# A change to a kernel

A Trainium2 kernel in raw Bass. Each change is traced through the code before it is run; then its result is given, and at the end why.

## The inputs

From the reference program:

~~~python
D_MODEL = 1024
BATCH = 1
SEQ = 512
DEPTH = 2
PLE_DIM = 256
HEAD_DIM = 64
SB_WIDTH = D_MODEL // 4
SB_HEADS = SB_WIDTH // HEAD_DIM
MLA_WIDTH = D_MODEL // 2
MLA_HEADS = MLA_WIDTH // HEAD_DIM
MLA_NOPE_DIM = 64
MLA_ROPE_DIM = 32
MLA_V_DIM = HEAD_DIM
MLA_Q_RANK = 384
MLA_KV_RANK = 256
CONV_WIDTH = D_MODEL // 4
CONV_K = 3
MIX_WIDTH = SB_WIDTH + MLA_WIDTH + CONV_WIDTH
IN_SIZES = (SB_WIDTH, SB_WIDTH, SB_WIDTH,
            MLA_Q_RANK, MLA_KV_RANK, MLA_ROPE_DIM,
            CONV_WIDTH, CONV_WIDTH, CONV_WIDTH)
IN_WIDTH = sum(IN_SIZES)
D_FF = 2816
Q_BLOCK = 128
ROPE_BASE = 10000.0
EPS = 1e-6
NEG_INF = -1e30
DEPTH_2 = 1
POOL_WINDOWS = (2, 4, 8, 16)
POOL_GROUPS = len(POOL_WINDOWS)
POOL_WIDTH = D_MODEL // 2
POOL_GROUP_DIM = POOL_WIDTH // POOL_GROUPS
RNN_WIDTH = D_MODEL
RNN_HEADS = 16
RNN_HEAD_DIM = RNN_WIDTH // RNN_HEADS
RNN_CONV = 4
LRU_C = 8.0
D_FF_2 = 3 * D_MODEL
FFN_CONV = 3
N_BRANCH = 2
RMS_EPS = 1e-6
IN_POOL = POOL_WIDTH
def setup_inputs(seed=0):
    out = dict(first_inputs(seed))
    for name, value in second_inputs(seed + 1).items():
        if name != "x":
            out[name + "_2"] = value
    return out
def setup_inputs(seed=0):
    import zlib
    import numpy as np
    out = dict(_drawn_inputs(seed))
    spreads = {}
    factors = {'g_mla_q': 7.43,
     'g_mla_kv': 4.621,
     'g_ffn2_post': 2.736,
     'g_ple_pre': 3.691,
     'g_mix_post_2': 2.882,
     'pool_scale_2': 3.359,
     'b_rg_gates_2': 50.554,
     'g_ffn_post_2': 3.14,
     'ffn_conv_b_2': 8.0,
     'g_ple_gate_2': 8.0,
     'g_ple_post_2': 6.029,
     'conv_b_2': 3.296}
    for name, (base, spread) in spreads.items():
        noise = np.random.default_rng([zlib.crc32(name.encode()), seed]).standard_normal(out[name].shape)
        drawn = base * np.exp(spread * noise) if base else spread * noise
        out[name] = __import__('jax').numpy.asarray(drawn.astype(out[name].dtype))
    for name, factor in factors.items():
        out[name] = (out[name] * factor).astype(out[name].dtype)
    return out
~~~

## The kernel

This version passes the check below. Parts that the changes do not touch are left out, as marked.

~~~python
from contextlib import ExitStack
import numpy as np
import concourse.bass as bass
from concourse import mybir
F32 = mybir.dt.float32
F32R = mybir.dt.float32r
BF16 = mybir.dt.bfloat16
I32 = mybir.dt.int32
ACT = mybir.ActivationFunctionType
ALU = mybir.AluOpType
AXX = mybir.AxisListType.X
P = 128
T = 512
TC = T // P
# ... lines 15 to 24 left out
SB_HEADS = 4
HD = 64
MLA_HEADS = 8
ROPE = 32
# ... lines 29 to 36 left out
KB = 1024
# ... lines 38 to 41 left out
    def done(self, *events):
        self.count += self.step
        for event in events:
            assert self.table.get(event, self.count) == self.count, event
            self.table[event] = self.count
        return self.handle, self.step
    def at(self, *event):
        return self.handle, self.table[event] if self.counted else 1
# ... lines 50 to 70 left out
class Weights:
    def __init__(self, a):
        self.a, self.units, self.place = a, [], {}
        for s, kind in enumerate(STAGES):
# ... lines 75 to 102 left out
    def mix(self, s):
        l = layer_of(s)
        for no, (col, width) in enumerate(((512, 512), (1024, 512), (1440, 512), (1952, 256), (0, 512))):
# ... lines 106 to 125 left out
    def mix2(self, s):
        for no, col in enumerate((512, 1024, 0, 1536, 2048, 2560, 3072, 3584, 4096)):
# ... lines 128 to 144 left out
        return [self[s, name, k] for k in range(count - 4, count)]
    def tiles(self):
        own = {u: NSPLIT + i for s in range(len(STAGES)) for i, u in enumerate(self.held(s))}
        own.update({u: 2 * NSPLIT + i for s in (4, 8) for i, u in enumerate(self.first(s)[:2])})
        tile, before, last, ring = [], [], {}, 0
        for u in range(len(self.units)):
            t = own.get(u, ring % NSPLIT)
            ring += u not in own
            tile.append(t)
            before.append(last.get(t))
            last[t] = u
        return tile, before
    def size(self, u):
        return sum(shape[0] * shape[1] for _, shape in self.units[u])
def build_program(nc, a, out):
# ... lines 160 to 166 stand in the diff
            assert cursor[0] <= nc.sbuf_usable_end, (cursor[0], nc.sbuf_usable_end)
            return start
        def at(name, shape, dt, offset):
            return nc.alloc_sbuf_tensor_at(name, shape, dt, offset=int(offset))
        def sb(name, shape, dt=F32):
            size = 4
            for n in shape[1:]:
                size *= n
            return at(name, shape, dt, take(size))
        X = sb("X", [P, DC, T])
        halves_at = cursor[0]
        HH = sb("HH", [P, DC, T], F32R)
        HL = sb("HL", [P, DC, T], F32R)
        hid_at = take(96 * KB)
        raw = [sb(f"raw{i}", [P, UNIT]) for i in range(NRAW)]
        WH = [sb(f"WH{i}", [P, UNIT], F32R) for i in range(NSPLIT)]
        WL = [sb(f"WL{i}", [P, UNIT], F32R) for i in range(NSPLIT)]
        R = sb("R", [P, T])
        RP = sb("RP", [P, T])
        g_at = cursor[0]
        G = [sb(f"G{i}", [P, T]) for i in range(2)]
        U = [sb(f"U{i}", [P, T]) for i in range(2)]
        posi = at("posi", [P, T], I32, g_at)
        ang, turns = U
        rope_at = take(4 * KB)
        consts_at = cursor[0]
        consts = sb("consts", [P, CONSTS])
        round_ones = at("round_ones", [P, P], F32R, consts_at + 4 * 5 * P)
        par = sb("par", [P, 2 * 75 + 92 + 120])
        first_gains = sb("first_gains", [P, DC])
        eps = sb("eps", [P, 1])
        tiny = sb("tiny", [P, 1])
        first_means = sb("first_means", [P, 16])
# ... lines 200 to 205 stand in the diff
        ntri = consts[:, 3 * P:4 * P]
        mask01 = consts[:, 4 * P:5 * P]
        rot = consts[:, 7 * P:8 * P]
        inv_count = consts[:, 8 * P + 1:8 * P + 17]
        four_rows, four_turned = (consts[:, 8 * P + 17 + i * ROPE:8 * P + 17 + (i + 1) * ROPE] for i in range(2))
        inv = consts[:, 8 * P:8 * P + 1]
        ident16, mask_sb, mask_mla = masks[:, 0, :], masks[:, 1, :], masks[:, 2, :]
        cosT = at("cosT", [P, T], F32, rope_at)
        sinT = at("sinT", [P, T], F32, rope_at + 2 * KB)
        def hid_tile(name, shape, kb, dt=F32):
            return at(name, shape, dt, hid_at + kb * KB)
        HIDH = hid_tile("HIDH", [P, 24, T], 0, F32R)
        HIDL = hid_tile("HIDL", [P, 24, T], 48, F32R)
        Y = hid_tile("Y", [P, DC, T], 0)
        raw += [hid_tile(f"first_raw{i}", [P, UNIT], 28 + 4 * i) for i in range(FIRST)]
        QS = hid_tile("QS", [P, 2, T], 0)
        KS = hid_tile("KS", [P, 2, T], 4)
        VS = hid_tile("VS", [P, TC, 256], 8)
        QM = hid_tile("QM", [P, MLA_HEADS, T], 12)
        KM = hid_tile("KM", [P, MLA_HEADS, T], 28)
        VF = hid_tile("VF", [P, 2, T], 28)
        VM = hid_tile("VM", [P, TC, 512], 44)
        KR = hid_tile("KR", [P, T], 52)
        CQ = hid_tile("CQ", [P, 5, T], 54)
        CH = hid_tile("CH", [P, 5, T], 64, F32R)
        CL = hid_tile("CL", [P, 5, T], 74, F32R)
        CS = hid_tile("CS", [P, 5, T], 64)
        CV = hid_tile("CV", [P, 6, T], 84)
        QR = hid_tile("QR", [P, 2, T], 84)
# ... lines 235 to 242 stand in the diff
        WR = hid_tile("WR", [P, DC, ROPE], 74)
        PTOK = hid_tile("PTOK", [P, 2, T], 44)
        PTL = hid_tile("PTL", [P, 2, T], 44, F32R)
        PTH = hid_tile("PTH", [P, 2, T], 92, F32R)
        PTOK2 = hid_tile("PTOK2", [P, 2, T], 48)
        PTL2 = hid_tile("PTL2", [P, 2, T], 48, F32R)
        PTH2 = hid_tile("PTH2", [P, 2, T], 76, F32R)
        SQC = hid_tile("SQC", [P, 4, HALF], 44)
        E = hid_tile("E", [P, DC, T], 28)
        SQY = [hid_tile(f"SQY{i}", [P, HALF], 24 + i) for i in range(2)]
        SQX = [U[1], hid_tile("SQX", [P, T], 26)]
        XSH = hid_tile("XSH", [P, T], 26, F32R)
        XSL = at("XSL", [P, T], F32R, g_at + 6 * KB)
        SQ_WIDE = [hid_tile(f"SQ_WIDE{i}", [P, T], 24 + 2 * i) for i in range(2)]
        TOTAL_Y = [U[0][:, h * HALF:(h + 1) * HALF] for h in range(2)]
        TOTAL_X = [TZ[:, h, :] for h in range(2)]
        ES = hid_tile("ES", [P, DC, T], 80)
        for i, kb in enumerate((16, 52, 60, 68, 76, 84)):
# ... lines 261 to 265 left out
        UP = hid_tile("UP", [P, TC, T], 32)
        UPL = hid_tile("UPL", [P, TC, T], 32, F32R)
# ... lines 268 to 272 left out
        PH = hid_tile("PH", [P, TC, T], 88, F32R)
        gate_blocks = hid_tile("gate_blocks", [P, DC, P], 88)
        pw = at("pw", [P, TC, P], F32, rope_at)
        lam = at("lam", [P, 3, 8], F32, rope_at + 2 * KB)
        CG = [at(f"CG{j}", [P, T], F32, rope_at + 2 * KB * j) for j in range(2)]
        banks = ctx.enter_context(nc.psum_tensor("banks", [P, DC, T], F32))
        ps = [banks[:, i, :] for i in range(DC)]
# ... lines 280 to 282 left out
        pe = sem("s_tensor")
        act = sem("s_scalar")
        vec = sem("s_vector")
# ... lines 286 to 343 left out
        y_place = {q: i for i, q in enumerate(y_order)}
# ... lines 345 to 359 left out
        def split_high(e, u):
# ... lines 361 to 363 left out
            e.activation(WH[tile_of[u]][:, 0:n], raw[raw_of(u)][:, 0:n], ACT.Copy).then_inc(*high.done((u,)))
        def split_low(e, u):
            n = W.size(u)
            e.wait_ge(*high.at(u))
            e.tensor_tensor(WL[tile_of[u]][:, 0:n], raw[raw_of(u)][:, 0:n], WH[tile_of[u]][:, 0:n].bitcast(F32),
                            ALU.subtract).then_inc(*low.done((u,)))
# ... lines 370 to 378 left out
        ROUNDS = SB_HEADS // 2 * TC
        STEPS = MLA_HEADS // 2 * TC
        def half_rows(h):
            return slice(h * HD, h * HD + HD)
        def key_tile(r):
            return TC - 1 - r % TC
# ... lines 385 to 390 left out
        def sb_weights(p):
            return SW if p else SW_FIRST[:, :, 2:2 + TC, :]
        def sync_program(e):
            for u, parts in enumerate(W.units):
# ... lines 395 to 419 left out
        def sync_between(e, u):
# ... lines 421 to 423 left out
            if u == W[0, "down", 6]:
                e.wait_ge(*vec.at("hidden_low", 0, FF // P - 1))
                e.dma_start(posi[:], a["positions"].to_broadcast([P, T])).then_inc(*pos_in.done(("positions",)))
            for s in (1, 5):
                if u == W[s, "key"]:
                    e.wait_ge(*vec.at("k_rope", s))
                    e.wait_ge(*vec.at("v_turned", s, 1))
                    e.dma_start(KM[rows32, :, :], KR[rows32, :].unsqueeze(1).to_broadcast([ROPE, MLA_HEADS, T])
# ... lines 432 to 456 left out
        def sync_store(e):
# ... lines 458 to 460 left out
            for h, c in enumerate(LAST_COLUMNS):
# ... lines 462 to 464 left out
        def trio(e, o, wh, wl, ah, al, start, stop, skip=False):
            e.matmul(o, wh, ah, start=start, stop=False, skip_group_check=skip)
            e.matmul(o, wl, ah, start=False, stop=False, skip_group_check=skip)
            return e.matmul(o, wh, al, start=False, stop=stop, skip_group_check=skip)
# ... lines 469 to 472 left out
        def tensor_warm(e):
            e.wait_ge(*vec.at("zeros"))
            for i in (0, 2):
                e.matmul(ps[i][:].rearrange("p (i c) -> p i c", c=P), masks[:, 0, :],
                         masks[:, 0, :].unsqueeze(1).to_broadcast([P, TC, P]), start=True, stop=False)
# ... lines 478 to 481 left out
        def tensor_program(e):
            tensor_warm(e)
            for s, kind in enumerate(STAGES):
# ... lines 485 to 516 left out
        def tensor_group(e, s, name, units, cols, banks, free, after={}, early=None):
            for kp, u in enumerate(units):
                wh, wl = high_of(u), low_of(u)
                e.wait_ge(*low.at(u))
                for i, bank in enumerate(banks):
# ... lines 522 to 532 left out
                    events = ([(name, s, i)] if kp == 3 else []) + ([("unit", u)] if i == len(banks) - 1 else [])
# ... lines 534 to 565 left out
        def tensor_first_group(e, s, name, cols, free):
# ... lines 567 to 570 left out
            for h in range(2):
                for kp, u in enumerate(units):
# ... lines 573 to 601 left out
        def tensor_first_rows(e, units, operand, ready, free, banks=range(DC)):
            for k, u in enumerate(units[:-NSPLIT]):
# ... lines 604 to 606 left out
                for b in banks if k == 0 else range(DC):
# ... lines 608 to 631 left out
        def tensor_last_rows(e, s, units, operand, ready, free, banks=range(DC)):
            tensor_first_rows(e, units, operand, ready, free, banks)
# ... lines 634 to 703 left out
        def tensor_ple(e, s):
# ... lines 705 to 718 left out
            for kp, u in enumerate(units):
# ... lines 720 to 731 left out
        def tensor_last(e, s):
            tensor_first_gates(e, s)
            units = [W[s, "gate", 1, kp] for kp in range(4)]
            for i in range(4):
                b = 4 + i
                e.wait_ge(*{6: act.at("embedding_scale"), 7: act.at("x_scale", s)}.get(b, act.at("embedding", s, b)))
                for h, columns in enumerate(LAST_COLUMNS if i == 3 else (slice(0, T),)):
# ... lines 739 to 741 left out
                    for kp, u in enumerate(units):
# ... lines 743 to 756 left out
        def tensor_mix(e, s):
            def in_group(no, cols, banks, free, after={}, early=None):
                tensor_group(e, s, f"in{no}", [W[s, "in", no, kp] for kp in range(4)], cols, banks, free, after, early)
# ... lines 760 to 768 left out
            def turn_values():
                for j in range(2):
                    e.wait_ge(*vec.at("in", s, 0, j))
                    e.wait_ge(*vec.at("in", s, 1, j))
                    for t in range(TC):
# ... lines 774 to 794 left out
            free += [[act.at("sb_weights", s, ROUNDS - 1)]] * 2 + [[vec.at("mixed_low", s, 5)], [vec.at("mixed_low", s, 1)]]
# ... lines 796 to 798 left out
        def tensor_attention(e, s):
# ... lines 800 to 847 left out
            def score(t):
                q, i = t // TC, t % TC
# ... lines 850 to 862 left out
            def turn(t):
                i = t % TC
# ... lines 865 to 871 left out
            def values(bank, vals, head, weights, *event):
                for j in range(TC):
                    for h in range(2):
                        rest = slice(j * P, T)
                        target, source = ps[bank][half_rows(h), rest], weights(h, j)
                        if len(source.shape) == 3:
                            target = target.rearrange("p (i c) -> p i c", c=P)
                        last = e.matmul(target, vals[:, j, (head + h) * HD:(head + h + 1) * HD], source, start=j == 0,
                                        stop=j == TC - 1)
                last.then_inc(*pe.done(event))
            def lat_values(q):
# ... lines 883 to 886 left out
                values(6, VM, 2 * q, lambda h, j: turned[:, j + 1:TC + 1, j, :] if h else
                       turned[:, j, j:TC, :].rearrange("p i c -> p (i c)"), "lat_values", s, q)
            def sb_values(p):
                e.wait_ge(*act.at("sb_weights", s, 4 * p + 3))
                e.wait_ge(*(vec.at("mixed_low", s, 0) if p else act.at("value", s, 3)))
                values(7, VS, 2 * p, lambda h, j: sb_weights(p)[:, h, j, j * P:T], "sb_values", s, p)
            def logits(r):
                p, j = r // TC, key_tile(r)
                if r:
                    e.wait_ge(*act.at("sb_weights", s, r - 1))
                else:
                    e.wait_ge(*act.at("latent_scale", s, 1))
                    e.wait_ge(*vec.at("in", s, 4, 3))
                for h in range(2):
                    rr = half_rows(h)
                    last = e.matmul(ps[4 + h][:, j * P:T], KS[rr, p, j * P:(j + 1) * P], QS[rr, p, j * P:T],
                                    start=True, stop=True)
# ... lines 904 to 917 stand in the diff
                last.then_inc(*pe.done(("sb_sum", s, r)))
            q_rope(0)
            logits(0)
            q_rope(1)
            q_nope(0)
            after_sum(0)
            rotated(0)
            logits(1)
            rotated(1)
            q_nope(1)
            q_nope(2)
            after_sum(1)
            key(0)
            logits(2)
# ... lines 932 to 987 left out
        def tensor_mix2(e, s):
            def in_group(no, banks, free, after={}, early=None):
                tensor_group(e, s, f"in{no}", [W[s, "in", no, kp] for kp in range(4)], wide, banks, free, after, early)
# ... lines 991 to 1024 left out
            for k, u in enumerate(units):
# ... lines 1026 to 1051 left out
        def scalar_x_sum_high(e, s):
            e.wait_ge(*vec.at("x_sum", s))
            e.activation(two(XSH), TZ[:, :, part(0)], ACT.Copy).then_inc(*act.done(("x_sum_high", s)))
# ... lines 1055 to 1069 left out
        def scalar_products(e, s, h, n):
            e.wait_ge(*pe.at("y", s, h, n))
            scalar_y_square(e, s, h, n, ps[n][:, part(h)])
            e.activation(Y[:, n, part(h)], ps[n][:, part(h)], ACT.Copy, scale=post_gain(s, n)).then_inc(*act.done(
# ... lines 1074 to 1077 left out
        def scalar_high(e, s, h, m):
            e.wait_ge(*vec.at("x", s, h, m))
            for n in (2 * m, 2 * m + 1):
                e.activation(HH[:, n, part(h)], X[:, n, part(h)], ACT.Copy, scale=pre_gain(s, n)).then_inc(*act.done(
# ... lines 1082 to 1129 left out
        def scalar_embeddings(e, s, *banks):
            for b in banks:
                e.wait_ge(*pe.at("embedding", s, b))
                e.activation(E[:, b, :], ps[b][:], ACT.Copy).then_inc(*act.done(("embedding", s, b)))
# ... lines 1134 to 1137 left out
        def scalar_program(e):
            scalar_start(e)
            for s, kind in enumerate(STAGES):
# ... lines 1141 to 1164 left out
                if u:
                    scalar_x_square(e, 0, 0, u - 1)
            scalar_x_square(e, 0, 0, 3)
            for m in range(4):
                scalar_x_square(e, 0, 1, m)
            scalar_masks(e)
        def scalar_first_high(e, u, c, *event):
            e.activation(WH[tile_of[u]][:, c], raw[raw_of(u)][:, c], ACT.Copy).then_inc(*high.done(event))
        def scalar_first_input(e, n, columns, *halves):
            e.activation(HH[:, n, columns], X[:, n, columns], ACT.Copy, scale=pre_gain(0, n)).then_inc(*act.done(
                *[("h_high", 0, h, n) for h in halves]))
        def scalar_masks(e):
            e.wait_ge(*consts_in.at("consts"))
            e.wait_ge(*pe.at("warm"))
            for i, c0 in enumerate((0, 5 * P, 6 * P)):
# ... lines 1180 to 1185 stand in the diff
                e.activation(table[:], table[:], ACT.Sin).then_inc(*act.done((name,)))
        def scalar_ffn(e, s):
            n_groups = groups(s)
            second = s > 8
            for g in range(n_groups):
                ahead = ([W[s, "gu", g + 1, kp] for kp in range(4)] if g < n_groups - 1 else
                         [W[s, "down", k] for k in range(4)])
                if g == 1 and s in (2, 6):
                    scalar_tokens(e, s + 1, PTOK)
                for kp in range(3):
                    if g == 0 and kp == 1:
                        scalar_x_sum_high(e, s)
                    if g == 0 and kp == 2:
                        scalar_x_scale(e, s)
                    split_high(e, ahead[kp])
# ... lines 1201 to 1208 left out
                for j in range(2):
                    e.wait_ge(*vec.at("hidden", s, 2 * g + j))
                    e.activation(HIDH[:, 2 * g + j, :], U[j][:], ACT.Copy).then_inc(*act.done(
# ... lines 1212 to 1219 left out
        def scalar_tokens(e, s, tokens):
# ... lines 1221 to 1223 left out
            e.activation(token_high(s)[:], tokens[:], ACT.Copy).then_inc(*act.done(("tokens_high", s)))
# ... lines 1225 to 1281 left out
        def scalar_last(e, s):
# ... lines 1283 to 1290 left out
            for n in range(DC):
                for h, columns in enumerate(LAST_COLUMNS if n == DC - 1 else (slice(0, T),)):
                    scalar_sigmoid(e, s, n, columns, ("gate", s, h, n) if n > 3 else ("gate", s, n))
        def scalar_mix(e, s):
# ... lines 1295 to 1314 left out
            for c in range(5):
                e.wait_ge(*vec.at("latent_normed", s, c))
                e.activation(CH[:, c, :], CQ[:, c, :], ACT.Copy).then_inc(*act.done(("latent_high", s, c)))
# ... lines 1318 to 1324 left out
        def scalar_attention(e, s):
            def conv_high(j):
                e.wait_ge(*vec.at("conv", s, j))
                e.activation(HH[:, 6 + j, :], CV[:, 4 + j, :], ACT.Copy).then_inc(*act.done(("conv_high", s, j)))
            def q_rope(i):
                e.wait_ge(*vec.at("conv_low", s, 1))
                e.wait_ge(*pe.at("q_rope", s, i))
                e.activation(QR[:, i, :], ps[6 + i][:], ACT.Copy, scale=QK ** -0.5).then_inc(*act.done(
                    ("q_rope", s, i)))
            def q_nope(b):
                e.wait_ge(*pe.at("q_nope", s, b))
                for q in range(2):
                    e.activation(QM[0:HD, 2 * b + q, :], ps[b][q * HD:(q + 1) * HD, :], ACT.Copy,
                                 scale=QK ** -0.5).then_inc(*act.done(("q_nope", s, b) if q else ("q_nope", s, b, 0)))
            def key(n):
                e.wait_ge(*pe.at("key", s, n))
                for q in range(2):
                    e.activation(KM[0:HD, 2 * n + q, :], ps[key_bank(n)][q * HD:(q + 1) * HD, :], ACT.Copy
                                 ).then_inc(*act.done(("key", s, n) if q else ("key", s, n, 0)))
            def value(t):
                e.wait_ge(*pe.at("value", s, t))
                e.activation(VM[:, t, :], ps[value_bank(t)][:], ACT.Copy).then_inc(*act.done(("value", s, t)))
            def lat_exp(t):
                w = (t % TC + 1) * P
# ... lines 1349 to 1353 left out
                    e.activation(PB[c][:, 0:w], ps[h][:, 0:w], ACT.Exp, bias=stats[:, c:c + 1],
                                 accum_out=stats[:, 4 + c:5 + c]).then_inc(*act.done(("lat_exp", s, t, h)))
            def magnitude(r):
                j = key_tile(r)
                e.wait_ge(*pe.at("sb_logits", s, r))
                if r:
                    e.wait_ge(*vec.at("sb_softplus", s, r - 1))
                e.activation(TZ[:, :, j * P:T], banks[:, 4:6, j * P:T], ACT.Abs).then_inc(*act.done(("sb_abs", s, r)))
            def log_part(r):
                t1 = TZ[:, :, key_tile(r) * P:T]
                e.wait_ge(*act.at("sb_abs", s, r))
                e.activation(t1, t1, ACT.Exp, scale=-1.0).then_inc(*act.done(("sb_small", s, r)))
                e.wait_ge(*act.at("sb_small", s, r))
                e.activation(t1, t1, ACT.Ln, bias=1.0).then_inc(*act.done(("sb_log", s, r)))
# ... lines 1368 to 1373 stand in the diff
                e.activation(sb_weights(r // TC)[:, :, j, j * P:T], banks[:, 4:6, j * P:T], ACT.Exp).then_inc(*act.done(("sb_weights", s, r)))
            def keep(bank, what, n, chunk):
                e.wait_ge(*pe.at(what, s, n))
                e.activation(HH[:, chunk, :], ps[bank][:], ACT.Copy).then_inc(*act.done(("mixed_high", s, chunk)))
            conv_high(0)
# ... lines 1379 to 1395 stand in the diff
            lat_exp(1)
            magnitude(3)
# ... lines 1398 to 1403 stand in the diff
            weights(3)
# ... lines 1405 to 1416 stand in the diff
            weights(5)
# ... lines 1418 to 1423 stand in the diff
            weights(6)
            lat_exp(12)
# ... lines 1426 to 1431 stand in the diff
            split_high(e, W[s, "out", 3])
            keep(6, "lat_values", 3, 2 + 3)
            keep(7, "sb_values", 1, 1)
        def scalar_mix2(e, s):
            ahead = list(MIX2_AHEAD)
            def fetch(n):
                for _ in range(n):
                    split_high(e, ahead.pop(0))
            def gates(n):
                e.wait_ge(*pe.at("lru_gates", s, n))
                for q in range(2):
                    rr = half_rows(q)
                    e.activation(LX[rr, n, :], ps[gate_bank(n, q)][rr, :], ACT.Sigmoid, bias=col2("b_rg_gates_2", n)[rr, :]
                                 ).then_inc(*act.done(("lru_r", s, n) if q else ("lru_r", s, n, 0)))
# ... lines 1446 to 1467 left out
            def branch_out(n):
# ... lines 1469 to 1471 left out
                e.activation(LXH[:, n, :], XC[:, n, :], ACT.Copy).then_inc(*act.done(("lru_high", s, n)))
# ... lines 1473 to 1508 left out
            for g in range(4):
# ... lines 1510 to 1512 left out
                e.activation(PH[:, g, :], ps[4 + g][:], ACT.Copy, scale=col2("pool_scale_2", g)).then_inc(*act.done(
# ... lines 1514 to 1533 left out
            for n in range(DC):
# ... lines 1535 to 1537 left out
                e.activation(HH[:, n, :], GR[:, n, :], ACT.Copy).then_inc(*act.done(("merged_high", s, n)))
# ... lines 1539 to 1542 left out
        def stt(e, o, in0, scalar, in1, op0, op1):
            return e.scalar_tensor_tensor(out=o, in0=in0, scalar=scalar, in1=in1, op0=op0, op1=op1)
        def vector_program(e):
            vector_start(e)
            for s, kind in enumerate(STAGES):
# ... lines 1548 to 1575 left out
        def vector_first_input_low(e, n):
            e.wait_ge(*act.at("h_high", 0, 1, n))
            stt(e, HL[:, n, :], X[:, n, :], pre_gain(0, n), HH[:, n, :].bitcast(F32), ALU.mult, ALU.subtract
                ).then_inc(*vec.done(("h_low", 0, 0, n), ("h_low", 0, 1, n)))
        def vector_first_low(e, u, c, *event):
            e.wait_ge(*high.at(*event))
            e.tensor_tensor(WL[tile_of[u]][:, c], raw[raw_of(u)][:, c], WH[tile_of[u]][:, c].bitcast(F32), ALU.subtract
                            ).then_inc(*low.done(event))
        def vector_tables(e):
# ... lines 1585 to 1589 left out
            for name, t, quarter in (("sin", sinT, 0.0), ("cos", cosT, 0.25)):
# ... lines 1591 to 1593 left out
                e.tensor_scalar(turns[:], turns[:], MAGIC, MAGIC, ALU.add, ALU.subtract).then_inc(*vec.done((name, 1)))
                e.wait_ge(*vec.at(name, 1))
                stt(e, t[:], turns[:], -C1, ang[:], ALU.mult, ALU.add).then_inc(*vec.done((name, 2)))
                for i, c in enumerate((-C2, -C3)):
                    e.wait_ge(*vec.at(name, 2 + i))
                    stt(e, t[:], turns[:], c, t[:], ALU.mult, ALU.add).then_inc(*vec.done((name, 3 + i)))
# ... lines 1600 to 1606 left out
        def vector_low_chunk(e, s, h, n):
            e.wait_ge(*act.at("h_high", s, h, n))
            stt(e, HL[:, n, part(h)], X[:, n, part(h)], pre_gain(s, n), HH[:, n, part(h)].bitcast(F32), ALU.mult,
                ALU.subtract).then_inc(*vec.done(("h_low", s, h, n)))
        def vector_x_sum(e, s, h, m):
# ... lines 1612 to 1617 left out
            if m == 3 and h == 1:
                for half in range(2):
                    e.wait_ge(*vec.at("x_pairs", s, half, 3))
                e.tensor_tensor(TZ[:, :, part(0)], TZ[:, :, part(0)], TZ[:, :, part(1)], ALU.add).then_inc(*vec.done(
                    ("x_sum", s)))
        def vector_x_sum_low(e, s):
            e.wait_ge(*act.at("x_sum_high", s))
            e.tensor_tensor(two(XSL), TZ[:, :, part(0)], two(XSH).bitcast(F32), ALU.subtract).then_inc(*vec.done(
# ... lines 1626 to 1632 left out
        def vector_x(e, s, h, m, then=None):
            if m == 0:
                e.wait_ge(*act.at("y_scale", s, h))
            if STAGES[s] == "ple":
                for n in (2 * m, 2 * m + 1):
                    e.wait_ge(*vec.at("y", s, h, n))
                    y = Y[:, n, part(h)]
                    last = stt(e, y, y, post_gain(s, n), RP[:, part(h)], ALU.mult, ALU.mult)
            else:
                e.wait_ge(*act.at("y", s, h, 2 * m + 1))
                last = e.tensor_tensor(pair(Y, m, h), pair(Y, m, h),
                                       RP[:, part(h)].unsqueeze(1).to_broadcast([P, 2, HALF]), ALU.mult)
# ... lines 1645 to 1705 left out
        def vector_tokens(e, s, tokens):
            e.wait_ge(*act.at("tokens_high", s))
            e.tensor_tensor(token_low(s)[:], tokens[:], token_high(s)[:].bitcast(F32), ALU.subtract).then_inc(*vec.done(
# ... lines 1709 to 1711 left out
        def vector_ffn(e, s):
            n_groups = groups(s)
            second = s > 8
            for g in range(n_groups):
# ... lines 1716 to 1744 left out
                for j in range(2):
                    k = 2 * g + j
                    e.wait_ge(*act.at("hidden_high", s, k))
                    e.tensor_tensor(HIDL[:, k, :], U[j][:], HIDH[:, k, :].bitcast(F32), ALU.subtract
# ... lines 1749 to 1761 left out
        def vector_conv(e, s, g, j):
# ... lines 1763 to 1766 left out
            for k, sh in ((1, 1), (0, 2)):
                e.wait_ge(*vec.at("gate_conv", s, g, j, k + 1))
                stt(e, CG[j][:, sh:T], G[j][:, 0:T - sh], fw_cols[:, k, j:j + 1], CG[j][:, sh:T], ALU.mult, ALU.add
# ... lines 1770 to 1836 left out
        def vector_last(e, s):
# ... lines 1838 to 1856 left out
            def scaled_embedding(n):
                stt(e, E[:, n, :], E[:, n, :], post_gain(s, n), U[1][:], ALU.mult, ALU.mult).then_inc(*vec.done(
# ... lines 1859 to 1901 left out
        def vector_mix(e, s):
# ... lines 1903 to 1906 left out
            def take(no, b, o, *waits):
                e.wait_ge(*pe.at(f"in{no}", s, b))
                scaled(e, o, b, s, "in", s, no, b)
# ... lines 1910 to 1922 left out
            for j in range(2):
                take(0, j, VF[:, j, :])
# ... lines 1925 to 1941 left out
            for j in range(2):
                e.wait_ge(*pe.at("v_turned", s, j))
                e.tensor_copy(VS[:, :, j * P:(j + 1) * P], ps[4 + j][:].rearrange("p (t c) -> p t c", t=TC)
                              ).then_inc(*vec.done(("v_turned", s, j)))
            fetch(2)
            for j in range(4):
                take(2, j, CV[:, j, :])
            fetch(1)
            for c in range(5):
                g, scale = ((gain("g_mla_q", s, c), RP) if c < 3 else (gain("g_mla_kv", s, c - 3), U[1]))
                e.wait_ge(*act.at("latent_scale", s, c // 3))
                stt(e, CQ[:, c, :], CQ[:, c, :], g, scale[:], ALU.mult, ALU.mult).then_inc(*vec.done(
# ... lines 1954 to 1962 left out
            for c in range(5):
                e.wait_ge(*act.at("latent_high", s, c))
                e.tensor_tensor(CL[:, c, :], CQ[:, c, :], CH[:, c, :].bitcast(F32), ALU.subtract
# ... lines 1966 to 1971 left out
            for j in range(2):
                e.wait_ge(*pe.at("in4", s, j))
                stt(e, QS[:, j, :], ps[j][:], HD ** -0.5, R[:], ALU.mult, ALU.mult).then_inc(*vec.done(("in", s, 4, j)))
            for j in range(2):
                take(4, 2 + j, KS[:, j, :])
# ... lines 1977 to 1981 left out
        def vector_short_conv(e, s, j):
# ... lines 1983 to 1990 left out
            for k, sh in ((1, 1), (0, 2)):
                e.wait_ge(*vec.at("conv_tap", s, j, k + 1))
                stt(e, CV[:, 4 + j, sh:T], CV[:, 2 + j, 0:T - sh], tap(k), CV[:, 4 + j, sh:T], ALU.mult, ALU.add
# ... lines 1994 to 1996 left out
        def vector_attention(e, s):
            def conv_low(j):
                e.wait_ge(*act.at("conv_high", s, j))
                e.tensor_tensor(HL[:, 6 + j, :], CV[:, 4 + j, :], HH[:, 6 + j, :].bitcast(F32), ALU.subtract
# ... lines 2001 to 2019 left out
                    e.tensor_scalar(KM[0:HD, 2 * n + q, :], ps[key_bank(n)][q * HD:(q + 1) * HD, :], 1.0, None, ALU.mult
                                    ).then_inc(*vec.done(("key", s, n) if q else ("key", s, n, 0)))
            def score_max(t):
                c, w = t % 2 * 2, (t % TC + 1) * P
                e.wait_ge(*pe.at("score", s, t))
                e.tensor_reduce(out=stats[:, c:c + 2], in_=banks[:, 0:2, 0:w], axis=AXX, op=ALU.max, negate=True
                                ).then_inc(*vec.done(("score_max", s, t)))
            def divide(t):
                c, w = t % 2 * 2, (t % TC + 1) * P
                e.wait_ge(*act.at("lat_exp", s, t, 1))
                e.reciprocal(stats[:, 8 + c:10 + c], stats[:, 4 + c:6 + c]).then_inc(*vec.done(("soft_scale", s, t)))
                e.wait_ge(*vec.at("soft_scale", s, t))
                for h in range(2):
                    e.tensor_scalar(PB[c + h][:, 0:w], PB[c + h][:, 0:w], stats[:, 8 + c + h:9 + c + h], None, ALU.mult
# ... lines 2034 to 2055 stand in the diff
                for h in range(2):
                    e.wait_ge(*pe.at("turned", s, t, h))
                    if q > 1:
                        e.wait_ge(*pe.at("lat_values", s, q - 2))
                    e.tensor_copy(blocks[:, i + 1, 0:i + 1, :] if h else blocks[:, 0:i + 1, i, :],
                                  ps[2 + h][:, 0:(i + 1) * P].rearrange("p (j c) -> p j c", j=i + 1)
                                  ).then_inc(*vec.done(("turned", s, t, h)))
            def keep(bank, chunk):
                e.wait_ge(*act.at("mixed_high", s, chunk))
                e.tensor_tensor(HL[:, chunk, :], ps[bank][:], HH[:, chunk, :].bitcast(F32), ALU.subtract
                                ).then_inc(*vec.done(("mixed_low", s, chunk)))
# ... lines 2067 to 2075 stand in the diff
            q_cos(1)
            q_rope(0)
            q_nope(2)
            q_rope(1)
            q_nope(3)
            key(0)
# ... lines 2082 to 2087 stand in the diff
            score_max(2)
            turned(0)
# ... lines 2090 to 2095 stand in the diff
            turned(2)
# ... lines 2097 to 2102 stand in the diff
            turned(4)
            divide(6)
            turned(5)
            score_max(7)
# ... lines 2107 to 2112 stand in the diff
            divide(8)
            turned(7)
            keep(6, 2 + 0)
            divide(9)
# ... lines 2117 to 2122 stand in the diff
            keep(7, 0)
            turned(9)
            score_max(12)
            divide(11)
            turned(10)
            divide(12)
            score_max(13)
            turned(11)
            keep(6, 2 + 1)
            divide(13)
            turned(12)
            score_max(14)
            turned(13)
# ... lines 2136 to 2141 stand in the diff
            turned(15)
            keep(7, 1)
            keep(6, 2 + 3)
            split_low(e, W[s, "out", 2])
            split_low(e, W[s, "out", 3])
        def vector_mix2(e, s):
            ahead = list(MIX2_AHEAD)
            def fetch(n):
                for _ in range(n):
                    split_low(e, ahead.pop(0))
            def take(no, o, c0, first_bank=0):
                for j in range(4):
                    e.wait_ge(*pe.at(f"in{no}", s, j))
                    scaled(e, o[:, c0 + j, :], first_bank + j, s, "in", s, no, j)
            def conv(n):
# ... lines 2157 to 2161 left out
                for k, sh in ((2, 1), (1, 2), (0, 3)):
                    e.wait_ge(*vec.at("conv_tap", s, n, k + 1))
                    stt(e, XC[:, n, sh:T], LX[:, n, 0:T - sh], tap(k), XC[:, n, sh:T], ALU.mult, ALU.add
# ... lines 2165 to 2168 left out
            def pool_rest(g):
# ... lines 2170 to 2173 left out
                stt(e, UP[:, g, width:T], src[:, width:T], 1.0 / width, UP[:, g, width:T], ALU.mult, ALU.subtract
                    ).then_inc(*vec.done(("pool_means", s, g)))
                e.wait_ge(*vec.at("pool_means", s, g))
                e.tensor_tensor(UP[:, g, 0:width], first_means[:, 0:width], UP[:, g, 0:width], ALU.subtract
                                ).then_inc(*vec.done(("pool", s, g)))
            def scan_pair(n0):
                for n in (n0, n0 + 1):
                    e.wait_ge(*act.at("lru_ln2", s, n))
                    e.tensor_tensor(TH[:, n, :], TH[:, n, :], G[n % 2][:], ALU.subtract).then_inc(*vec.done(
# ... lines 2183 to 2193 left out
            def branch_out(n):
# ... lines 2195 to 2197 left out
                e.tensor_tensor(LGL[:, n, :], XC[:, n, :], LXH[:, n, :].bitcast(F32), ALU.subtract
# ... lines 2199 to 2212 left out
            take(0, LX, 0)
# ... lines 2214 to 2217 left out
            take(1, LX, 4, 4)
# ... lines 2219 to 2226 left out
            take(2, UP, 0)
            scan_in(3)
            fetch(1)
            for no in (3, 4):
# ... lines 2231 to 2238 left out
                take(no, LG, 4 * no - 12)
# ... lines 2240 to 2243 left out
            take(5, GP, 0, 4)
# ... lines 2245 to 2250 left out
            take(6, GP, 4)
# ... lines 2252 to 2258 left out
            take(7, GR, 0, 4)
            fetch(1)
            for g in range(4):
                e.wait_ge(*act.at("pool_high", s, g))
                stt(e, UPL[:, g, :], ps[4 + g][:], col2("pool_scale_2", g), PH[:, g, :].bitcast(F32), ALU.mult,
                    ALU.subtract).then_inc(*vec.done(("pool_low", s, g)))
# ... lines 2265 to 2268 left out
            take(8, GR, 4)
# ... lines 2270 to 2283 left out
            def merged_low(n):
                e.wait_ge(*act.at("merged_high", s, n))
                e.tensor_tensor(HL[:, n, :], GR[:, n, :], HH[:, n, :].bitcast(F32), ALU.subtract
# ... lines 2287 to 2303 left out
            fetch(2)
            fetch(4)
            assert not ahead
            vector_end(e, s)
        def gpsimd_program(e):
            for s, kind in enumerate(STAGES):
                if kind == "mix":
                    gpsimd_mix(e, s)
                if kind == "mix2":
                    gpsimd_mix2(e, s)
        def gpsimd_mix(e, s):
            e.wait_ge(*act.at("latent_square", s, 1))
            e.tensor_tensor(CS[:, 0, :], CS[:, 0, :], CS[:, 1, :], ALU.add).then_inc(*pool.done(("q_pair", s)))
            e.wait_ge(*act.at("latent_square", s, 2))
            e.wait_ge(*pool.at("q_pair", s))
# ... lines 2319 to 2332 stand in the diff
                src, step, side = UP[:, g, :], 1, 0
                e.wait_ge(*vec.at("in", s, 2, g))
                if g:
                    e.wait_ge(*vec.at("pool", s, g - 1))
                while step < width:
                    dst = U[side]
                    e.tensor_tensor(dst[:, step:T], src[:, step:T], src[:, 0:T - step], ALU.add).then_inc(*pool.done(
                        ("window_sum", s, g, step)))
                    e.wait_ge(*pool.at("window_sum", s, g, step))
                    last = 2 * step == width
                    e.tensor_copy(dst[:, 0:step], src[:, 0:step]).then_inc(*pool.done(
                        ("window", s, g) if last else ("window_part", s, g, step)))
                    if not last:
                        e.wait_ge(*pool.at("window_part", s, g, step))
                    src, step, side = dst[:], 2 * step, 1 - side
# ... lines 2348 to 2377 left out
def constant_table():
# ... lines 2379 to 2387 left out
    half = ROPE // 2
    freq = np.float32(ROPE_BASE) ** (-np.arange(half, dtype=np.float32) / np.float32(half))
    for m in range(P):
        if m % ROPE < half:
            c[m + half, 7 * P + m] = -1
        else:
            c[m - half, 7 * P + m] = 1
        c[m, 8 * P] = freq[m % half]
# ... lines 2396 to 2401 left out
def layout(inputs):
    v = {name: np.ascontiguousarray(inputs[name]) for name in INPUTS}
    x = by_columns(v["x"][0])
    v["x"] = np.ascontiguousarray(x.reshape(P, DC, T).transpose(1, 0, 2))
    for name in ("p", "p_2"):
        v[name] = np.ascontiguousarray(np.stack([by_columns(one[0]) for one in v[name]]))
    layer, second = param_rows()
    rows = [v[name][l].reshape(k, P) for l in range(LAYERS) for name, k in layer]
    rows += [v[name][0].reshape(k, P) for part in second for name, k in part]
    for name in [name for name, _ in layer] + [name for part in second for name, _ in part]:
        del v[name]
    v["params"] = np.ascontiguousarray(np.concatenate(rows).T)
    v["constants"] = constant_table()
    return v
# ... lines 2416 to 2422 stand in the diff
        aps[name] = nc.dram_tensor(f"in_{name}", v.shape, mybir.dt.from_np(v.dtype), kind="ExternalInput").ap()
    out = nc.dram_tensor("out_x", (DC, P, T), F32, kind="ExternalOutput").ap()
    build_program(nc, aps, out)
    y = run_bass_kernel_spmd(nc, [arrays], core_ids=[0]).results[0]["out_x"]
    return np.ascontiguousarray(y.reshape(1, D, T).transpose(0, 2, 1))
~~~

## The check

Each version is built for the chip and then run in the instruction-level simulator with its race detector on. The run must end, and the outputs must be finite and agree with the reference within bounds. A version can fail by a data race, a semaphore race, a deadlock, NaN or inf, wrong values, a read of memory that it has not written, or a refusal by the build. The simulator fills memory that was never written with NaN and refuses most reads of bytes that still belong to an earlier tile.

## Change 1, to the kernel above

~~~diff
--- before.py
+++ after.py
@@ -160,7 +160,7 @@
     with ExitStack() as ctx:
         def sem(name, step=1):
             return Signal(ctx.enter_context(nc.semaphore(name)), step)
-        cursor = [16 * KB + 128]
+        cursor = [KB + 128]
         def take(size):
             start = cursor[0]
             cursor[0] += (size + 31) // 32 * 32
@@ -200,6 +200,10 @@
         stats = sb("stats", [P, 12])
         masks = sb("masks", [P, 3, P], BF16)
         fw_cols = sb("fw_cols", [P, 4, 2])
+        round_nones = sb("round_nones", [P, P], F32R)
+        round_ntri = at("round_ntri", [P, P], F32R, consts_at + 4 * 6 * P)
+        SPH = [sb(f"SPH{j}", [P, 2, (TC - j) * P], F32R) for j in range(TC)]
+        widest_sp = take(4 * KB)
         ident = consts[:, 0:P]
         ones = consts[:, P:2 * P]
         nones = consts[:, 2 * P:3 * P]
@@ -235,8 +239,9 @@
         PT = [hid_tile(f"PT{i}", [P, TC + 1, TC, P], 52 + 10 * i) for i in range(2)]
         SW = hid_tile("SW", [P, 2, TC, T], 72)
         SW_FIRST = at("SW_FIRST", [P, 2, DC, T], F32, halves_at)
-        SP = hid_tile("SP", [P, 2, T], 88)
-        SS = hid_tile("SS", [P, 2, T], 92)
+        sp_at = [widest_sp, hid_at + 91 * KB, hid_at + 89 * KB, hid_at + 88 * KB]
+        SP = [at(f"SP{j}", [P, 2, (TC - j) * P], F32, sp_at[j]) for j in range(TC)]
+        SPL = [at(f"SPL{j}", [P, 2, (TC - j) * P], F32R, sp_at[j]) for j in range(TC)]
         PB = [R, RP, U[0], U[1]]
         TZ = at("TZ", [P, 2, T], F32, g_at)
         rows32, turned32 = slice(HD, HD + ROPE), slice(HD + ROPE, P)
@@ -904,14 +909,19 @@
                 last.then_inc(*pe.done(("sb_logits", s, r)))
             def after_sum(r):
                 j = key_tile(r)
-                rest = slice((j + 1) * P, T)
-                e.wait_ge(*vec.at("sb_masked", s, r))
+                if r == 0:
+                    e.wait_ge(*act.at("round_sums", 1))
+                e.wait_ge(*vec.at("sb_softplus", s, r))
+                for earlier in range(TC - 1, j, -1):
+                    for h in range(2):
+                        for half in (SPH, SPL):
+                            e.matmul(ps[4 + h][:, earlier * P:T], round_nones[:], half[earlier][:, h, :], start=False,
+                                     stop=False, skip_group_check=True)
+                e.wait_ge(*vec.at("sb_low", s, r))
                 for h in range(2):
-                    e.matmul(ps[4 + h][:, j * P:T], ntri, SP[:, h, j * P:T], start=False, stop=False, skip_group_check=True)
-                if j < TC - 1:
-                    e.wait_ge(*(pool if j < TC - 2 else vec).at("sb_running", s, r - 1))
-                    for h in range(2):
-                        e.matmul(ps[4 + h][:, rest], nones, SS[:, h, rest], start=False, stop=False, skip_group_check=True)
+                    for half in (SPH, SPL):
+                        e.matmul(ps[4 + h][:, j * P:T], round_ntri[:], half[j][:, h, :], start=False, stop=False,
+                                 skip_group_check=True)
                 for h in range(2):
                     last = e.matmul(ps[4 + h][:, j * P:(j + 1) * P], ident16, mask_sb, start=False, stop=True,
                                     skip_group_check=True)
@@ -1180,6 +1190,8 @@
                 e.activation(masks[:, i, :], consts[:, c0:c0 + P], ACT.Copy).then_inc(*act.done(("masks", i)))
             e.wait_ge(*act.at("masks", 2))
             e.activation(round_ones[:], ones, ACT.Copy).then_inc(*act.done(("round_ones",)))
+            for i, (rounded, exact) in enumerate(((round_ntri, ntri), (round_nones, nones))):
+                e.activation(rounded[:], exact, ACT.Copy).then_inc(*act.done(("round_sums", i)))
         def scalar_tables(e):
             for name, table in (("sin", sinT), ("cos", cosT)):
                 e.wait_ge(*vec.at(name))
@@ -1368,6 +1380,10 @@
             def softplus(r):
                 magnitude(r)
                 log_part(r)
+            def sums_high(r):
+                j = key_tile(r)
+                e.wait_ge(*vec.at("sb_masked", s, r))
+                e.activation(SPH[j][:], SP[j][:], ACT.Copy).then_inc(*act.done(("sb_high", s, r)))
             def weights(r):
                 j = key_tile(r)
                 e.wait_ge(*pe.at("sb_sum", s, r))
@@ -1379,17 +1395,20 @@
             conv_high(1)
             softplus(0)
             q_rope(0)
+            sums_high(0)
             q_rope(1)
             weights(0)
             split_high(e, W[s, "key"])
             softplus(1)
             split_high(e, W[s, "value"])
+            sums_high(1)
             q_nope(0)
             weights(1)
             q_nope(1)
             softplus(2)
             key(1)
             key(3)
+            sums_high(2)
             lat_exp(0)
             weights(2)
             value(0)
@@ -1398,6 +1417,7 @@
             value(1)
             log_part(3)
             lat_exp(2)
+            sums_high(3)
             split_high(e, W[s, "out", 0])
             value(2)
             lat_exp(3)
@@ -1405,12 +1425,14 @@
             lat_exp(4)
             softplus(4)
             value(3)
+            sums_high(4)
             lat_exp(5)
             weights(4)
             lat_exp(6)
             softplus(5)
             keep(7, "sb_values", 0, 0)
             lat_exp(7)
+            sums_high(5)
             keep(6, "lat_values", 0, 2 + 0)
             split_high(e, W[s, "out", 1])
             lat_exp(8)
@@ -1418,6 +1440,7 @@
             lat_exp(9)
             softplus(6)
             lat_exp(10)
+            sums_high(6)
             split_high(e, W[s, "out", 2])
             keep(6, "lat_values", 1, 2 + 1)
             lat_exp(11)
@@ -1426,6 +1449,7 @@
             lat_exp(13)
             softplus(7)
             lat_exp(14)
+            sums_high(7)
             keep(6, "lat_values", 2, 2 + 2)
             lat_exp(15)
             weights(7)
@@ -2034,22 +2058,19 @@
                                     ).then_inc(*vec.done(("soft", s, t, h)))
             def masked(r):
                 j = key_tile(r)
-                diag = slice(j * P, (j + 1) * P)
                 e.wait_ge(*act.at("sb_log", s, r))
                 if r:
                     e.wait_ge(*pe.at("sb_sum", s, r - 1))
-                    if key_tile(r - 1) > 0:
-                        e.wait_ge(*vec.at("sb_running", s, r - 1))
-                    if 0 < key_tile(r - 1) < TC - 1:
-                        e.wait_ge(*pool.at("sb_running", s, r - 1))
-                stt(e, SP[:, :, j * P:T], banks[:, 4:6, j * P:T], 0.0, TZ[:, :, j * P:T], ALU.max, ALU.add
+                stt(e, SP[j][:], banks[:, 4:6, j * P:T], 0.0, TZ[:, :, j * P:T], ALU.max, ALU.add
                     ).then_inc(*vec.done(("sb_softplus", s, r)))
                 e.wait_ge(*vec.at("sb_softplus", s, r))
-                e.tensor_tensor(SP[:, :, diag], SP[:, :, diag], mask01.unsqueeze(1).to_broadcast([P, 2, P]), ALU.mult
-                                ).then_inc(*vec.done(("sb_masked", s, r)))
-                if j > 0:
-                    e.wait_ge(*vec.at("sb_masked", s, r))
-                    e.tensor_copy(SS[:, :, diag], SP[:, :, diag]).then_inc(*vec.done(("sb_running", s, r)))
+                e.tensor_tensor(SP[j][:, :, 0:P], SP[j][:, :, 0:P], mask01.unsqueeze(1).to_broadcast([P, 2, P]),
+                                ALU.mult).then_inc(*vec.done(("sb_masked", s, r)))
+            def sums_low(r):
+                j = key_tile(r)
+                e.wait_ge(*act.at("sb_high", s, r))
+                e.tensor_tensor(SPL[j][:], SP[j][:], SPH[j][:].bitcast(F32), ALU.subtract).then_inc(*vec.done(
+                    ("sb_low", s, r)))
             def turned(t):
                 q, i = t // TC, t % TC
                 blocks = PT[q % 2]
@@ -2067,9 +2088,11 @@
             conv_low(0)
             conv_low(1)
             masked(0)
+            sums_low(0)
             q_rotated(0)
             masked(1)
             split_low(e, W[s, "key"])
+            sums_low(1)
             q_rotated(1)
             q_cos(0)
             split_low(e, W[s, "value"])
@@ -2082,6 +2105,7 @@
             key(2)
             masked(2)
             score_max(0)
+            sums_low(2)
             score_max(1)
             divide(0)
             divide(1)
@@ -2090,6 +2114,7 @@
             turned(1)
             masked(3)
             score_max(3)
+            sums_low(3)
             divide(2)
             divide(3)
             score_max(4)
@@ -2097,6 +2122,7 @@
             score_max(5)
             masked(4)
             turned(3)
+            sums_low(4)
             divide(4)
             score_max(6)
             divide(5)
@@ -2107,6 +2133,7 @@
             split_low(e, W[s, "out", 0])
             masked(5)
             score_max(8)
+            sums_low(5)
             divide(7)
             turned(6)
             score_max(9)
@@ -2117,6 +2144,7 @@
             score_max(10)
             masked(6)
             turned(8)
+            sums_low(6)
             split_low(e, W[s, "out", 1])
             score_max(11)
             divide(10)
@@ -2136,6 +2164,7 @@
             divide(14)
             masked(7)
             score_max(15)
+            sums_low(7)
             keep(6, 2 + 2)
             turned(14)
             divide(15)
@@ -2319,14 +2348,6 @@
             e.tensor_tensor(CS[:, 0, :], CS[:, 0, :], CS[:, 2, :], ALU.add).then_inc(*pool.done(("q_squares", s)))
             e.wait_ge(*act.at("latent_square", s, 4))
             e.tensor_tensor(CS[:, 3, :], CS[:, 3, :], CS[:, 4, :], ALU.add).then_inc(*pool.done(("kv_squares", s)))
-            for r in range(ROUNDS):
-                j = key_tile(r)
-                if 0 < j < TC - 1:
-                    rest = slice((j + 1) * P, T)
-                    e.wait_ge(*vec.at("sb_running", s, r))
-                    e.wait_ge(*pe.at("sb_sum", s, r))
-                    e.tensor_tensor(SS[:, :, rest], SS[:, :, rest], SP[:, :, rest], ALU.add
-                                    ).then_inc(*pool.done(("sb_running", s, r)))
         def gpsimd_mix2(e, s):
             for g in range(4):
                 width = POOL_WINDOWS[g]
@@ -2416,7 +2437,7 @@
 def kernel(**inputs):
     import concourse.bacc as bacc
     from concourse.bass_utils import run_bass_kernel_spmd
-    nc = bacc.Bacc("TRN2", target_bir_lowering=False, num_devices=1)
+    nc = bacc.Bacc("TRN2", target_bir_lowering=False, num_devices=1, dynamic_dma_scratch_size=KB)
     arrays, aps = {}, {}
     for name, v in layout(inputs).items():
         arrays[f"in_{name}"] = v
~~~

### Trace

1. Hunks in order.
- Cursor starts at KB+128, not 16*KB+128.
- New `round_nones`, `round_ntri` (over consts columns 6P..7P), `SPH[0..3]`, `widest_sp`.
- `SP` and `SS` become `SP[j]`/`SPL[j]`, sharing `sp_at[j]`.
- `after_sum` (banks 4, 5): F32R matmuls on high and low halves; waits `round_sums`, `sb_softplus`, `sb_low`.
- `scalar_masks`: two more copies, `round_sums` 0 and 1.
- Scalar: `sums_high(r)` defined and placed 8 times.
- Vector: `masked` rewritten, `sums_low(r)` placed 8 times.
- GpSimd: running-sum loop removed.
- `Bacc` gets `dynamic_dma_scratch_size=KB`.

2. Space. Added per partition: `round_nones` 512; `SPH` 4096+3072+2048+1024 = 10240; `widest_sp` 4096; total 14848. The cursor starts 15360 lower. All sizes are multiples of 32, so the end moves down by 512 bytes, and the old end passed the assert. The lowered start needs the 15 KiB of descriptor scratch to be released; the last hunk does that. The Trainium skill's SBUF page calls this a software-DGE carveout. The printed DMAs issue from sync, and the printed GpSimd code issues none, so no printed user needs the ring.

3. Do the hid addresses overlap? `SP[3]` is 88..89 KB, `SP[2]` 89..91, `SP[1]` 91..94, `SP[0]` outside hid. They are disjoint, and `SW` ends at 88. `CV` spans 84..96, with chunk 4 at 92..94. `SP[1]` is first written by `masked(2)`, behind `sb_log` 2. Scalar reached that log after `q_rope`, which waits `vec.at("conv_low", s, 1)`; `conv_low` itself waits `conv_high`. Both readers of chunk 4 are therefore finished. `SP[3]` and `SP[2]` lie in chunks 2 and 3, which the old `SP` writes also covered. Their reader is the short convolution; `conv_high(j)` waits `vec.at("conv", s, j)` before scalar reaches the log that `masked` waits for. This closes.

4. `round_ntri` overwrites columns 6P..7P, which feed `masks[:, 2, :]`. The writes follow `e.wait_ge(*act.at("masks", 2))`, so that read has finished. The sources `ntri` (3P..4P) and `nones` (2P..3P) lie elsewhere, and `round_ones` holds 5P..6P. `rot` starts at 7P. PE waits for `("round_sums", 1)` at r=0, the later of two increments on one in-order engine, so `round_ntri` is also complete. The stored values of both tables are not printed, but the names and their use suggest -1 and 0, which rounding keeps.

5. `after_sum` arithmetic. r=0, j=3: no earlier blocks; `round_ntri` times `SPH[3]` and `SPL[3]`, width 128, into columns 384..512. r=1, j=2: earlier=3 adds 128 columns, then its own block adds 256. r=3, j=0: earlier 3, 2, 1 with widths 128, 256, 384, then 512. r=7 repeats this for the second pair. Each `half[earlier][:, h, :]` has (4-earlier)*128 columns, as does the target. Formerly `SS` held the sum of those blocks over the same columns, so the terms agree by linearity. All are `start=False` onto columns which `logits(r)` opened with `start=True`; the mask matmul still comes last. Each output is within one bank.

6. Operand legality: both matmul operands are F32R, with SBUF inputs. `SPH` is written as F32R by scalar, `SPL` as F32R by vector, and `round_*` as F32R by scalar. No F32/F32R mix is left in the new matmuls. The high/low split matches that of `CH`/`CL`, so precision should remain close.

7. PSUM order. Could the early `nones` matmuls hit banks 4 and 5 while they are read? Readers are `magnitude` and the `masked` stt. The stt waits `sb_log`, which follows `sb_abs`; PE waits `sb_softplus`, the stt's own completion. `sums_high` and `sums_low` touch SBUF only. The next scalar read, in `weights`, waits `sb_sum`. No collision.

8. Are the blocks stable while PE reads them? At r=1 PE reads `SPH[3]`/`SPL[3]`, whose `sb_low` 0 it waited for in `after_sum(0)`; `sb_low` follows `sb_high`. A rewrite comes only at r=4. `masked(4)` waits `sb_sum` 3, the last reader of `SP[3]`, and `sums_high(4)` waits `sb_masked` 4, so it inherits that order. Block 0 is used at r=3 and r=7, likewise covered. In `sums_low` the in-place write waits `sb_high`, so scalar's read of `SP[j]` is complete; `sb_high` in turn implies `sb_masked`. The vector read-after-write, which the skill's Vector page says the DRAIN does not make safe, is thus ordered too.

9. Removed waits. `sb_running` guarded `SS` only; `SS` and the pool loop go together, and no printed line still asks for that event. `TZ` keeps its `sb_softplus` wait in `magnitude`.

10. Deadlock, rounds 0 and 1. Scalar: softplus(0), q_rope(0), sums_high(0). Vector: masked(0), sums_low(0), q_rotated(0). PE: logits(0), q_rope(1), q_nope(0), after_sum(0), rotated(0). `sums_high(0)` needs only `masked(0)`, and scalar `q_rope(0)` needs a PE product issued before `after_sum(0)`. Round 1: `split_high(value)` stands before `sums_high(1)`. It formerly stood before `weights(1)`, on which `logits(2)` waits, so it could not depend on anything from `logits(2)` onward; on PE, only `after_sum(1)` and `key(0)` are newly at risk. The tile release is in left-out lines, but freeing a tile there would require its last use to be exactly `key(0)`, and the printed later `key` calls make that unlikely.

11. Round 2: scalar has key(1), key(3) before `sums_high(2)`; vector has `score_max(0)` before `sums_low(2)`. PE must therefore issue key(3) and score(0) before `after_sum(2)`. The PE order after `logits(2)` is left out, so this remains open.

12. Later rounds: does each interposed vector item have its scalar producer ahead of `sums_high`? r=3: `score_max(3)` needs bank 0/1 freed by `lat_exp(2)`, ahead. r=4: `turned(3)` needs `divide(3)` from `lat_exp(3)`, ahead. r=5: `score_max(8)` needs `lat_exp(7)`, ahead. r=6: `turned(8)` needs `divide(8)` from `lat_exp(8)`, ahead. r=7: `score_max(15)` needs `lat_exp(14)`, ahead. Conversely, `lat_exp(7)`, `(10)` and `(14)` need `score_max(7)`, `(10)`, `(14)`, all before the matching `masked`. Between scalar and vector there is no cycle. The PE positions are again unseen, as is that of `sb_values` 0, which scalar `keep(7, "sb_values", 0, 0)` needs before `sums_high(5)`.

13. Weighing. No race, space, shape or value fault is found. The riskiest new access is the rewriting of `SP[j]`/`SPH[j]` in the second pair while PE could still read it; `e.wait_ge(*pe.at("sb_sum", s, r - 1))` in `masked` closes it. The remaining risk is a deadlock through the unprinted PE order. The forecast is a pass.

Verdict before the run: it passes the check (chance of passing: 80 in 100).

### Result

The version passed the check. It also gave the right result on a Trainium2 chip.

## Why change 1 passed

A near version failed with a data race:

~~~text
PsumBankConflict: PSUM bank conflict (core 0): PE WRITE(banks) and the earlier DVE READ(banks) both use PSUM bank 4, partitions 0-31, and nothing orders them: the earlier instruction is DVE instruction #337 and engine PE is only synchronized with DVE instructions through #335.
[cut]
~~~

From that version to this one:

~~~diff
--- before.py
+++ after.py
@@ -912,4 +912,5 @@
                 if r == 0:
                     e.wait_ge(*act.at("round_sums", 1))
+                e.wait_ge(*vec.at("sb_softplus", s, r))
                 for earlier in range(TC - 1, j, -1):
                     for h in range(2):
~~~

The place where this could most easily break is bank 4 in `after_sum(r)` once `j < TC - 1`. DVE reads both banks in `stt(e, SP[j][:], banks[:, 4:6, j * P:T], ...)`, and PE then adds the `round_nones` products into `ps[4 + h][:, earlier * P:T]`.

What keeps it right is `e.wait_ge(*vec.at("sb_softplus", s, r))`, which waits on the increment carried by that same stt. The later wait on `sb_low` also implies this, but it stands after the `earlier` loop. At r=0 and r=4, where `j` is `TC - 1`, the loop is empty, so `sb_low` is enough there; in the other rounds it is not.

The near version differs by this line alone. Its message reports a PE write and an earlier DVE read, #337, in bank 4, with PE synchronized only through #335. Those are likely the first `round_nones` matmul and the stt of `masked(1)`; the message does not name them.

The rule is in the message and in the Trainium skill's PSUM page: two engines on one bank and quadrant need an order, whatever the columns. That page also says such an overlap raises an error on the chip and corrupts colliding reads. The near version on a chip: not run.

The rewriting of blocks in the second pair is held by `e.wait_ge(*pe.at("sb_sum", s, r - 1))` in `masked`.

The trace in hindsight. Step 7 decided it: it found the bank 4 and 5 readers and named the `sb_softplus` wait. Step 13 ranked the block rewrite as riskiest instead, which is also closed.

Step 9 is false in "`sb_running` guarded `SS` only". The removed pool loop read `SP[:, :, rest]`, so the old wait in `masked` also kept `SP` from being rewritten under that read. The conclusion stands because that reader is gone.

Step 4 guessed the values of `ntri` and `nones`. Steps 10 to 12 left the PE order and tile release open. The result settles these: values stay within bounds and no deadlock occurs. The recounted sums hold: 512 + 10240 + 4096 = 14848 against 15360 freed, 512 to spare.

To carry over. When part of a PSUM accumulation is moved ahead of the wait that used to precede it, check that the first moved matmul still waits for the completion of the last other-engine read of that bank, even if a wait further down would imply it.
